# A change to a kernel

A Trainium2 kernel in raw Bass. Each change is traced through the code before it is run; then its result is given, and at the end why.

## The inputs

From the reference program:

~~~python
D_MODEL = 2048
BATCH = 1
SEQ = 256
DEPTH = 2
N_MIXERS = 3
EPS = 1e-6
SB_HEADS = 16
SB_HEAD_DIM = D_MODEL // SB_HEADS
SB_BLOCK = 128
GM_WIDTH = D_MODEL
GM_GROUPS = 16
GM_GROUP_DIM = GM_WIDTH // GM_GROUPS
GM_CHUNK = 128
RET_HEADS = 8
RET_QK_DIM = D_MODEL // RET_HEADS
RET_V_DIM = 2 * D_MODEL // RET_HEADS
RET_CHUNK = 128
ROPE_BASE = 10000.0
D_FF = -(-8 * D_MODEL // (3 * 256)) * 256
kernel_name = "hybrid_sb_gmlp_retention_trunk"
_drawn_inputs = setup_inputs
def setup_inputs(seed: int = 0) -> dict:
    key = jax.random.key(seed)
    ks = jax.random.split(key, 20)
    D, f32 = D_MODEL, jnp.float32
    n_sb = len(range(0, DEPTH, N_MIXERS))
    n_gm = len(range(1, DEPTH, N_MIXERS))
    n_ret = len(range(2, DEPTH, N_MIXERS))
    def w(k, shape, fan_in):
        return jax.random.normal(k, shape, f32) * (fan_in ** -0.5)
    def gain(k, shape):
        return 1.0 + 0.02 * jax.random.normal(k, shape, f32)
    return {
        "x": jax.random.normal(ks[0], (BATCH, SEQ, D), f32),
        "sb_norm": gain(ks[1], (n_sb, D)),
        "sb_w_qkv": w(ks[2], (n_sb, D, 3 * D), D),
        "sb_w_o": w(ks[3], (n_sb, D, D), D),
        "gm_norm": gain(ks[4], (n_gm, D)),
        "gm_w_in": w(ks[5], (n_gm, D, 2 * GM_WIDTH), D),
        "gm_v_norm": gain(ks[6], (n_gm, GM_WIDTH)),
        "gm_w_s": w(ks[7], (n_gm, GM_GROUPS, GM_CHUNK, GM_CHUNK), GM_CHUNK),
        "gm_b_s": 1.0 + 0.1 * jax.random.normal(ks[8], (n_gm, GM_GROUPS, GM_CHUNK), f32),
        "gm_w_o": w(ks[9], (n_gm, GM_WIDTH, D), GM_WIDTH),
        "ret_norm": gain(ks[10], (n_ret, D)),
        "ret_w_qkvg": w(ks[11], (n_ret, D, 6 * D), D),
        "ret_gn": gain(ks[12], (n_ret, 2 * D)),
        "ret_w_o": w(ks[13], (n_ret, 2 * D, D), 2 * D),
        "ffn_norm": gain(ks[14], (DEPTH, D)),
        "ffn_w_gate_up": w(ks[15], (DEPTH, D, 2 * D_FF), D),
        "ffn_w_down": w(ks[16], (DEPTH, D_FF, D), D_FF),
        "final_norm": gain(ks[17], (D,)),
    }
def setup_inputs(seed=0):
    import zlib
    import numpy as np
    out = dict(_drawn_inputs(seed))
    spreads = {}
    factors = {'sb_norm': 3.363,
     'gm_norm': 4.231,
     'gm_v_norm': 24.365,
     'ffn_norm': 3.083,
     'final_norm': 7.972,
     'gm_b_s': 2.741}
    for name, (base, spread) in spreads.items():
        noise = np.random.default_rng([zlib.crc32(name.encode()), seed]).standard_normal(out[name].shape)
        drawn = base * np.exp(spread * noise) if base else spread * noise
        out[name] = __import__('jax').numpy.asarray(drawn.astype(out[name].dtype))
    for name, factor in factors.items():
        out[name] = (out[name] * factor).astype(out[name].dtype)
    return out
~~~

## The kernel

This version passes the check below. Parts that the changes do not touch are left out, as marked.

~~~python
import concourse.bass as bass
from concourse import mybir
from contextlib import ExitStack
def hybrid_trunk(nc, x, sb_norm, sb_w_qkv, sb_w_o, gm_norm, gm_w_in, gm_v_norm, gm_w_s, gm_b_s, gm_w_o,
                 ffn_norm, ffn_w_gate_up, ffn_w_down, final_norm, out):
    f32 = mybir.dt.float32
    f32r = mybir.dt.float32r
    bf16 = mybir.dt.bfloat16
    ALU = mybir.AluOpType
    ACT = mybir.ActivationFunctionType
    AX = mybir.AxisListType
    P = 128
    Q = 32
    S, D = x.shape
    RT = S // P
    F = ffn_w_down.shape[1]
    CH = 512
    KD = D // P
    KF = F // P
# ... lines 20 to 25 stand in the diff
    SB_SCALE = float(DH) ** -0.5
    RING = 4
    LEAD = 3
    KP = 2
    PD = KD // KP
    PF = KF // KP
    assert PD % RING == 0 and 2 * PF % RING == 0
    AT_QKV = 0
    AT_SBO = AT_QKV + 3 * ND * PD
    AT_UP = [AT_SBO + ND * PD, 0]
    AT_DOWN = [AT_UP[0] + 2 * NF * PD, 0]
# ... lines 37 to 39 left out
    AT_DOWN[1] = AT_UP[1] + 2 * NF * PD
# ... lines 41 to 46 left out
    with ctx:
        def sb(name, shape, dt=f32):
            return ctx.enter_context(nc.sbuf_tensor(name, shape, dt))
        def sem(name):
            return ctx.enter_context(nc.semaphore(name))
# ... lines 52 to 55 left out
        w_hi = sb("w_hi", [P, RING, KP, CH], f32r)
        w_lo = sb("w_lo", [P, RING, KP, CH], f32r)
        gate = sb("gate", [P, RT, CH])
        res = sb("res", [P, RT, CH])
        gain_bc = sb("gain_bc", [P, D])
# ... lines 61 to 66 left out
        junk = sb("junk", [P, RT, CH], bf16)
        sumsq = sb("sumsq", [P, 5, RT, ND])
        total = sb("total", [P, 6, RT])
        rstd = sb("rstd", [P, 6, RT])
# ... lines 71 to 77 left out
        assert (R0 - nc.lookup_mloc(w_hi).addr) % CH == 0
        HB = KF * S * 4
        def at(name, offset, shape, dt=f32):
            return nc.alloc_sbuf_tensor_at(name, shape, dt, offset=R0 + offset)
        hid_hi = at("hid_hi", 0, [P, KF, S], f32r)
        hid_lo = at("hid_lo", HB, [P, KF, S], f32r)
        rows_first = at("rows_first", 0, [KD, P])
        FREE = KD * S * 4
# ... lines 86 to 104 stand in the diff
        vn = at("vn", HB + FREE, [P, RT, D])
        wsT = at("wsT", HB + FREE + RT * D * 4, [P, KD, P])
        ws_raw = at("ws_raw", FREE, [P, KD, P])
        u_s = at("u_s", FREE + KD * P * 4, [P, RT, CH])
        ws_cur = at("ws_cur", FREE + KD * P * 4 + CB, [P, TC, P])
        acc = ctx.enter_context(nc.psum_tensor("acc", [P, 2 * RT * CH], f32))
        tp = [ctx.enter_context(nc.psum_tensor(f"tp{i}", [P, TC * S], f32)) for i in range(2)]
        raw_loaded = [sem(f"raw_loaded{i}") for i in range(RING)]
        hi_ready, lo_ready, used = sem("hi_ready"), sem("lo_ready"), sem("used")
        consts_filled, consts_ready = sem("consts_filled"), sem("consts_ready")
        first_loaded, rows_loaded = sem("first_loaded"), sem("rows_loaded")
        rows_turned, cols_ready = sem("rows_turned"), sem("cols_ready")
        x_loaded = [sem(f"x_loaded{c}") for c in range(ND)]
        x0_rest_loaded, w0_half_loaded = sem("x0_rest_loaded"), sem("w0_half_loaded")
        half_hi, half_lo, warm_filled = sem("half_hi"), sem("half_lo"), sem("warm_filled")
        n_turned = [sem(f"n{m}_turned") for m in range(4)]
        n_hi = [sem(f"n{m}_hi") for m in range(4)]
        n_lo = [sem(f"n{m}_lo") for m in range(4)]
# ... lines 123 to 133 stand in the diff
        f_res = [sem(f"f_res{i}") for i in range(2)]
        f_turned = [sem(f"f_turned{i}") for i in range(2)]
        f_hi = [sem(f"f_hi{i}") for i in range(2)]
        f_lo = [sem(f"f_lo{i}") for i in range(2)]
        vgain_loaded, fgain_loaded, ws_loaded = sem("vgain_loaded"), sem("fgain_loaded"), sem("ws_loaded")
        ws_turned, wsT_ready, gelu_ready, stats_ready = (sem("ws_turned"), sem("wsT_ready"), sem("gelu_ready"),
                                                         sem("stats_ready"))
        vn_step, vn_ready, ws_cur_ready, mixed_ready = (sem("vn_step"), sem("vn_ready"), sem("ws_cur_ready"),
# ... lines 142 to 149 stand in the diff
            return base // RING + it * (per // RING) + p // RING + 1
        def acc_at(chunk, rt):
            return acc[:, bass.ds(half(chunk) * (RT * CH) + rt * CH, CH)]
        def acc_both(chunk):
# ... lines 154 to 157 left out
        def _(sp):
            def load_x(cs, done):
                sp.dma_start(h[:, :, cs], x[:, cs].rearrange("(r p) n -> p r n", p=P)).then_inc(done, 16)
            def load(base, it, per, p, src, k0):
                if not (base == 0 and isinstance(it, int) and it == 0 and p < RING):
                    sp.wait_ge(lo_ready, base + it * per + p - RING + 1)
                sp.dma_start(raw[:, p % RING], src[:, k0:k0 + KP, :]).then_inc(raw_loaded[p % RING], 16)
            qkv = sb_w_qkv[0].rearrange("(k p) n -> p k n", p=P)
            def qkv_body(j, first):
                for sec in range(3):
                    src = qkv[:, :, bass.ds(j * CH + sec * D, CH)]
                    for p in range(PD):
                        if first and sec == 0 and p == 0:
                            sp.dma_start(raw[:, 0, 0:KP // 2], src[:, 0:KP // 2, :]).then_inc(w0_half_loaded, 16)
                            load_x(slice(0, CH // 2), x_loaded[0])
                            sp.dma_start(raw[:, 0, KP // 2:KP], src[:, KP // 2:KP, :]).then_inc(raw_loaded[0], 16)
# ... lines 174 to 178 left out
            def square(base, w, first=0):
                src = w.rearrange("(k p) n -> p k n", p=P)
# ... lines 181 to 183 left out
            def ffn(layer):
                up = ffn_w_gate_up[layer].rearrange("(k p) n -> p k n", p=P)
                with sp.Fori(0, NF) as i:
                    for sec in range(2):
                        src = up[:, :, bass.ds(i * CH + sec * F, CH)]
# ... lines 189 to 191 left out
                with sp.Fori(0, ND // 2) as i:
                    for cc in range(2):
                        src = down[:, :, bass.ds(i * (2 * CH) + cc * CH, CH)]
# ... lines 195 to 205 left out
            for sec in range(2):
                with sp.Fori(0, ND) as c:
                    for p in range(PD):
                        load(AT_GMI + sec * ND * PD, c, PD, p, w_in[:, :, bass.ds(c * CH + (1 - sec) * D, CH)], p * KP)
# ... lines 210 to 220 stand in the diff
                         (minus_half[:, :], -0.5), (left[:, ZW:ZW + 2], 1.0)):
                nc.gpsimd.memset(t, v).then_inc(consts_filled, 1)
            pool.wait_ge(consts_filled, 6)
            def select(t, op, fill, base, pattern, mul):
# ... lines 225 to 231 left out
            for m, src in enumerate((ffn_norm[0], gm_norm[0], ffn_norm[1])):
                nc.gpsimd.dma_start(rows[m * KD:(m + 1) * KD, :],
                                    src.rearrange("(k p) -> k p", p=P)).then_inc(rows_loaded, 16)
            nc.gpsimd.dma_start(rows[3 * KD:4 * KD, :], gm_b_s[0]).then_inc(rows_loaded, 16)
            def power(m):
                pool.wait_ge(n_total[m], 1)
                nc.gpsimd.tensor_tensor(out=rstd[:, m, :], in0=total[:, m, :], in1=minus_half[:, :],
                                        op=ALU.pow).then_inc(n_rstd[m], 1)
            power(0)
            nc.gpsimd.dma_start(gain_bc[:, :], gm_v_norm[0:1, :].to_broadcast([P, D])).then_inc(vgain_loaded, 16)
            power(1)
            pool.wait_ge(used, AT_GMI)
# ... lines 244 to 254 left out
        def _(act):
# ... lines 256 to 264 left out
            def turned_gained(m, c, seen):
                act.wait_ge(n_turned[m], seen)
                for k in range(TC):
                    last = nc.scalar.activation(tile(xT_hi, c * TC + k),
                                                tp[0 if m or half(c) == 0 else 1][:, k * S:(k + 1) * S], ACT.Copy,
                                                scale=cols[:, bass.ds(c * TC + (m * KD + k), 1)])
                last.then_inc(n_hi[m], 1)
            def x_tiles_gained(ks, seen):
                act.wait_ge(n_turned[0], seen)
                for k in ks:
                    nc.scalar.activation(tile(xT_hi, k), tp[half(k // TC)][:, (k % TC) * S:(k % TC + 1) * S], ACT.Copy,
                                         scale=cols[:, k:k + 1]).then_inc(n_hi[0], 1)
            def split_half(p, n, done):
                ks = slice(n * KP // 2, (n + 1) * KP // 2)
                nc.scalar.activation(w_hi[:, p, ks], raw[:, p, ks], ACT.Copy).then_inc(done, 1)
            def squares(m, c, src):
                for r in range(RT):
                    last = nc.scalar.activation(junk[:, r], src[:, r], ACT.Square,
                                                accum_out=sumsq[:, m, r, bass.ds(c, 1)])
                last.then_inc(n_sq[m], 1)
            def carry(which, m, c):
                act.wait_ge(res_ready[which], c + 1)
                nc.scalar.activation(h[:, :, bass.ds(c * CH, CH)], res[:, :, :], ACT.Copy)
                squares(m, c, res)
# ... lines 289 to 291 left out
            def q_or_k(j, sec, dst, done, t_end):
                act.wait_ge(used, AT_QKV + j * (3 * PD) + t_end)
                if not isinstance(j, int):
                    act.wait_ge(qk_turned, j * 2 - 1 + sec)
# ... lines 296 to 334 stand in the diff
            nc.scalar.activation(cols[:, 0:KD], tp[1][:, 0:KD], ACT.Copy).then_inc(cols_ready, 1)
            act.wait_ge(cols_ready, 1)
            x_tiles_gained((0, 1), 1)
            act.wait_ge(raw_loaded[0], 16)
# ... lines 339 to 346 left out
            def qkv_round(j, with_attention):
                for t in range(3 * PD):
# ... lines 349 to 351 left out
                    if not with_attention:
                        if 3 <= t < 3 + ND:
                            c = t - 3
                            if c:
                                act.wait_ge(n_sq[0], c)
                            squares(0, c, h[:, :, c * CH:(c + 1) * CH])
                        if t == 6:
                            act.wait_ge(rows_turned, 2)
                            nc.scalar.activation(cols[:, KD:5 * KD], tp[0][:, 0:4 * KD],
                                                 ACT.Copy).then_inc(cols_ready, 1)
                    if t == PD - 1:
                        if not with_attention:
                            act.wait_ge(n_rstd[0], 1)
                        q_or_k(j, 0, q_s, q_out, PD)
# ... lines 366 to 372 stand in the diff
            with act.Fori(1, ND) as j:
                qkv_round(j, True)
            g = ND - 1
# ... lines 376 to 388 stand in the diff
                if s == 2 * PD - 1:
                    norm_chunk(0, 1, 0)
            def residual_rest(which, m, base, first):
                with act.Fori(first, ND) as c:
                    for p in range(PD):
                        ahead(base, c, PD, p)
                        if p == 1:
# ... lines 396 to 399 left out
            def gate_silu(layer, i):
                act.wait_ge(used, AT_UP[layer] + PD + i * (2 * PD))
                for r in range(RT):
                    last = nc.scalar.activation(gate[:, r], acc_at(0, r), ACT.Silu,
                                                scale=rstd[:, 1 + 2 * layer, r:r + 1])
                last.then_inc(gate_ready[layer], 1)
            def hidden_high(layer, i):
                act.wait_ge(f_turned[layer], i + 1)
                nc.scalar.activation(hid_hi[:, bass.ds(i * TC, TC), :],
                                     tp[1][:, :].rearrange("p (k t) -> p k t", k=TC), ACT.Copy).then_inc(f_hi[layer], 1)
# ... lines 410 to 461 left out
            def y_high(c):
                act.wait_ge(y_turned, c + 1)
                nc.scalar.activation(hid_hi[:, bass.ds(c * TC, TC), :],
                                     tp[0][:, :].rearrange("p (k t) -> p k t", k=TC), ACT.Copy).then_inc(y_hi, 1)
# ... lines 466 to 474 left out
                u_chunk(c, True)
            for p in range(PD):
                ahead(AT_GMO, 0, PD, p)
                if p == 1:
# ... lines 479 to 492 stand in the diff
                    if t == PD and it == 0:
# ... lines 494 to 507 stand in the diff
                dve.wait_ge(hi_ready, base + it * per + p + 1)
                nc.vector.tensor_tensor(w_lo[:, p % RING], raw[:, p % RING], w_hi[:, p % RING].bitcast(f32),
                                        ALU.subtract).then_inc(lo_ready, 1)
            def ahead(base, it, per, p):
                if not (base == AT_DOWN[1] and isinstance(it, int) and base + it * per + p + LEAD >= PIECES):
# ... lines 513 to 521 left out
            def x_tiles_low(ks):
                for k in ks:
                    dve.wait_ge(n_hi[0], k // 2 * 2 + 2)
                    nc.vector.scalar_tensor_tensor(
                        out=tile(xT_lo, k), in0=tp[half(k // TC)][:, (k % TC) * S:(k % TC + 1) * S],
                        scalar=cols[:, k:k + 1], in1=tile(xT_hi, k).bitcast(f32), op0=ALU.mult,
                        op1=ALU.subtract).then_inc(n_lo[0], 1)
            def split_half(p, n, ready, seen, done):
                ks = slice(n * KP // 2, (n + 1) * KP // 2)
                dve.wait_ge(ready, seen)
                nc.vector.tensor_tensor(w_lo[:, p, ks], raw[:, p, ks], w_hi[:, p, ks].bitcast(f32),
                                        ALU.subtract).then_inc(done, 1)
            def turn_res(p, ready, seen, done):
# ... lines 535 to 543 left out
                if p == 5:
                    last.then_inc(done, 1)
            def mean_square(m, seen):
                dve.wait_ge(n_sq[m], seen)
                nc.vector.tensor_reduce(out=total[:, m, :], in_=sumsq[:, m], op=ALU.add, axis=AX.X).then_inc(n_step[m], 1)
                dve.wait_ge(n_step[m], 1)
                nc.vector.tensor_scalar(total[:, m, :], total[:, m, :], 1.0 / D, EPS, ALU.mult,
                                        ALU.add).then_inc(n_total[m], 1)
            def add_residual(which, chunk, seen, dst):
# ... lines 553 to 570 stand in the diff
                units = ((0, 1), (2,), (3,), (4,), (5,), (6,), (7,))[(t - 1) % PD]
                if t % PD == 1:
                    dve.wait_ge(ready, j + 1)
                for n in units:
                    for b in (2 * (n % 2), 2 * (n % 2) + 1):
                        a = n // 2
                        last = nc.vector.transpose(
                            dst[b * Q:(b + 1) * Q, :, :].rearrange("p k (r q t) -> p k r q t", r=RT, q=4)[:, :, :, a],
# ... lines 579 to 588 stand in the diff
                nc.vector.tensor_tensor_scan(left[:, ZW - 1::-1], keep[:, ZW - 1::-1], stop[:, ZW - 1::-1], 1.0,
                                             ALU.mult, ALU.max).then_inc(scan_ready, 1)
                dve.wait_ge(scan_ready, n)
                nc.vector.tensor_tensor(prob[:, :], take[:, :], left[:, 1:ZW + 1], ALU.mult).then_inc(prod_ready, 1)
                dve.wait_ge(prod_ready, n)
                for b in (0, 2):
                    last = nc.vector.tensor_tensor(prob[:, b * P:(b + 1) * P], prob[:, b * P:(b + 1) * P], below[:, :],
                                                   ALU.mult)
                last.then_inc(prob_ready, 1)
            def o_low(g, i):
                dve.wait_ge(o_hi, g * HG + (i + 1))
# ... lines 600 to 617 stand in the diff
            x_tiles_low((0, 1))
            split_half(0, 1, hi_ready, 1, lo_ready)
            x_tiles_low((2, 3))
            split_half(1, 0, half_hi, 2, half_lo)
            split_half(1, 1, hi_ready, 2, lo_ready)
# ... lines 623 to 626 left out
            def qkv_round(j, with_attention):
                for t in range(3 * PD):
                    if t in (1, 2) and not with_attention:
                        x_tiles_low(range((t + 1) * TC, (t + 2) * TC))
                    ahead(AT_QKV, j, 3 * PD, t)
                    if t == 6 and not with_attention:
                        mean_square(0, ND)
                    if with_attention:
# ... lines 635 to 658 stand in the diff
                if s == 2 * PD - 2:
                    add_residual(0, 0, AT_SBO + 2 * PD - 1, res[:, :, :])
                if s == 2 * PD - 1:
                    gained_low(1, 0, 1)
                    dve.wait_ge(n_sq[1], 1)
                    add_residual(0, 1, AT_SBO + 2 * PD, res[:, :, :])
            def residual_rest(which, m, base, first):
                with dve.Fori(first, ND) as c:
                    for p in range(PD):
                        ahead(base, c, PD, p)
                        turn_res(p, res_ready[which], c, n_turned[m])
                        if p == 7:
                            gained_low(m, c - 1, c)
                        if p == PD - 1:
                            dve.wait_ge(n_sq[m], c)
                            add_residual(which, c, base + PD + c * PD, res[:, :, :])
            residual_rest(0, 1, AT_SBO, 2)
            def up_out(layer, i):
                dve.wait_ge(used, AT_UP[layer] + 2 * PD + i * (2 * PD))
# ... lines 678 to 763 left out
            def gated(c):
                dve.wait_ge(mixed_ready, c + 1)
                dve.wait_ge(gelu_ready, c + (ND + 1))
                for r in range(RT):
                    for g in range(TC):
                        cs = slice(g * P, (g + 1) * P)
# ... lines 770 to 806 left out
            for p in range(PD):
                ahead(AT_GMO, 0, PD, p)
                if p == 1:
                    y_low(ND - 1)
                if p == PD - 1:
                    add_residual(2, 0, AT_GMO + PD, res[:, :, :])
# ... lines 813 to 818 stand in the diff
                    last = nc.vector.tensor_tensor(h[:, r, c * CH:(c + 1) * CH], h[:, r, c * CH:(c + 1) * CH],
                                                   gain_bc[:, c * CH:(c + 1) * CH], ALU.mult)
                last.then_inc(gained, 1)
            for it in range(ND // 2):
                for t in range(2 * PF):
                    c = 2 * it + t // PF
                    ahead(AT_DOWN[1], it, 2 * PF, t)
                    if it == 0 and t < PD:
                        turn_hidden(1, NF - 1, t)
                    if it == 0 and t == PD + 1:
# ... lines 829 to 861 stand in the diff
                if first and p < 2:
                    pe.wait_ge(half_lo, p + 1)
                else:
                    pe.wait_ge(lo_ready, base + it * per + p + 1)
                for k in range(KP):
                    kt = k0 + k
                    if first:
                        if p == 0 and k == KP // 2:
                            turn_x0(1, x0_rest_loaded)
                        if p < 2 and k == KP // 2:
                            pe.wait_ge(lo_ready, p + 1)
                        pe.wait_ge(n_lo[0], kt + 1)
                    for r in range(RT):
                        rs = slice(r * P, (r + 1) * P)
                        dst = acc_at(chunk, r)
# ... lines 877 to 880 left out
                last.then_inc(used, 1)
# ... lines 882 to 889 left out
            def turn_x(c):
# ... lines 891 to 895 left out
                turn(tp[c % 2], h[:, :, c * CH:(c + 1) * CH]).then_inc(n_turned[0], 1)
# ... lines 897 to 903 left out
            def warm_up(n):
                pe.wait_ge(warm_filled, 1)
                for _ in range(n):
                    nc.tensor.matmul(acc[:, 0:CH], junk[:, 0, 0:P], junk[:, 0, :], start=True, stop=True)
            def scores(g, i):
                if i == 0:
                    pe.wait_ge(qkT_ready, g * 2 + 2)
                    pe.wait_ge(v_out, g + 1)
                else:
                    pe.wait_ge(sig_ready, g * HG + i)
                for r in range(RT):
# ... lines 915 to 923 stand in the diff
                if i:
                    pe.wait_ge(pT_ready, g * HG + i)
                for b in range(3):
                    last = nc.tensor.transpose(tp[0][:, CH + b * P:CH + (b + 1) * P], prob[:, b * P:(b + 1) * P],
                                               ident[:, :])
                last.then_inc(pT_turned, 1)
            def values(g, i):
                pe.wait_ge(pT_ready, g * HG + (i + 1))
                if i >= 2:
                    pe.wait_ge(o_lo, g * HG + (i - 1))
# ... lines 934 to 952 stand in the diff
                        t = sec * PD + p
                        if p == 0 and (with_attention or sec == 2):
                            pe.wait_ge((k_out, v_out, q_out)[sec], j + (1 if sec == 2 else 0))
                        piece(AT_QKV, j, 3 * PD, t, j * 3 + sec, p * KP, KD, xT_hi, xT_lo,
                              first=not with_attention and sec == 0)
                        if not with_attention and t < 3:
                            turn_x(1 + t)
                        if not with_attention and t == 5:
# ... lines 961 to 974 left out
            pe.wait_ge(k_out, ND)
            for s, (c, p) in enumerate(SBO_PAIR):
                if p * KP >= (ND - 1) * TC and c == 0:
                    pe.wait_ge(o_lo, p * KP + KP)
                elif s == 0:
                    pe.wait_ge(o_lo, (ND - 1) * HG)
                if p == 0 and c == 1:
                    pe.wait_ge(v_out, ND)
                piece(AT_SBO, 0, 2 * PD, s, c, p * KP, KD, hid_hi, hid_lo)
                for i in range(HG):
                    if s == 6 + 2 * i:
                        values(g, i)
                    if s == 4 + 2 * i:
                        turn_prob(g, i)
                for i in range(HG):
                    if s == 2 + 2 * i:
                        scores(g, i)
            pe.wait_ge(res_ready[0], 1)
            turn(tp[0], res).then_inc(n_turned[1], 1)
            def residual_rest(which, base, hi, lo, first):
                with pe.Fori(first, ND) as c:
                    for p in range(PD):
                        piece(base, c, PD, p, c, p * KP, KD, hi, lo)
                    pe.wait_ge(res_ready[which], c)
            residual_rest(0, AT_SBO, hid_hi, hid_lo, 2)
            def ffn_up(layer, which):
                m = 1 + 2 * layer
                for t in range(2 * PD):
# ... lines 1003 to 1006 left out
                    if t == 1:
                        pe.wait_ge(res_ready[which], ND)
                        turn(tp[0], res).then_inc(n_turned[m], 1)
# ... lines 1010 to 1067 left out
            for p in range(PD):
                if p * KP % TC == 0:
                    pe.wait_ge(y_lo, p * KP // TC + 1)
                piece(AT_GMO, 0, PD, p, 0, p * KP, KD, hid_hi, hid_lo)
                if p == 1:
                    pe.wait_ge(y_ready, ND)
                    turn(tp[0], res).then_inc(y_turned, 1)
# ... lines 1075 to 1082 stand in the diff
                    if t == PF and it == 0:
                        pe.wait_ge(f_res[1], NF)
                    if t == PF and it > 0:
                        pe.wait_ge(res_ready[3], it * 2)
# ... lines 1087 to 1107 stand in the diff
def kernel(**inputs):
    import numpy as _np
    import concourse.bacc as _bacc
    from concourse import mybir as _mybir
# ... lines 1112 to 1127 left out
~~~

## The check

Each version is built for the chip and then run in the instruction-level simulator with its race detector on. The run must end, and the outputs must be finite and agree with the reference within bounds. A version can fail by a data race, a semaphore race, a deadlock, NaN or inf, wrong values, a read of memory that it has not written, or a refusal by the build. The simulator fills memory that was never written with NaN and refuses most reads of bytes that still belong to an earlier tile. The race detector takes semaphore waits and drains, with what follows from them, as order. Queue order serves between TensorE's matmuls and transposes, except in the row-tile case below; on another engine it does not order a compute instruction's write after an earlier compute instruction's read, whatever the distance. It also counts as data races, when nothing orders them, two engines on one PSUM bank and 32-partition quadrant, reads included; two matmuls from different row tiles of one tiling mode into one bank and quadrant; and two Pool instructions in which different Q7 cores both read or both write the same 16 partitions, the cores being counted from each operand's start partition. A wait on an engine's compute instruction covers its earlier compute instructions. Most reads of SBUF or PSUM bytes last written under another tensor's name are refused, padding included.

## Change 1, to the kernel above

~~~diff
--- before.py
+++ after.py
@@ -20,6 +20,7 @@
     ND = D // CH
     NF = F // CH
     TC = CH // P
+    A = (D - CH) // 2
     HEADS, DH = 16, D // 16
     HG = TC
     EPS = 1e-6
@@ -86,19 +87,15 @@
         CB = RT * CH * 4
         q_s = at("q_s", FREE, [P, RT, CH])
         k_s = at("k_s", FREE + CB, [P, RT, CH])
-        v_hi = at("v_hi", FREE + 2 * CB, [P, RT, CH], f32r)
-        qT_hi = at("qT_hi", FREE + 3 * CB, [P, HG, S], f32r)
-        kT_hi = at("kT_hi", FREE + 4 * CB, [P, HG, S], f32r)
-        v_lo = at("v_lo", HB + FREE + 2 * CB, [P, RT, CH], f32r)
-        qT_lo = at("qT_lo", HB + FREE + 3 * CB, [P, HG, S], f32r)
-        kT_lo = at("kT_lo", HB + FREE + 4 * CB, [P, HG, S], f32r)
+        v_f = at("v_f", FREE + 2 * CB, [P, RT, CH])
+        qT = at("qT", FREE + 3 * CB, [P, HG, S])
+        kT = at("kT", FREE + 4 * CB, [P, HG, S])
         ZW = 3 * P
         ZB = ZW * 4
         keep = at("keep", FREE + 5 * CB, [P, ZW])
         take = at("take", FREE + 5 * CB + ZB, [P, ZW])
         prob = at("prob", FREE + 5 * CB + 2 * ZB, [P, ZW])
-        probT_hi = at("probT_hi", FREE + 5 * CB + 3 * ZB, [P, ZW], f32r)
-        probT_lo = at("probT_lo", HB + FREE + 5 * CB, [P, ZW], f32r)
+        probT = at("probT", FREE + 5 * CB + 3 * ZB, [P, ZW])
         left = at("left", FREE + 5 * CB + 4 * ZB, [P, ZW + 2])
         q_t = at("q_t", HB + FREE, [P, HG, S])
         k_t = at("k_t", HB + FREE + CB, [P, HG, S])
@@ -123,11 +120,11 @@
         n_sq = [sem(f"n{m}_sq") for m in range(5)]
         n_step, n_total, n_rstd = ({m: sem(f"n{m}_{what}") for m in (0, 1, 2, 3, 5)}
                                    for what in ("step", "total", "rstd"))
-        q_out, k_out, v_high, v_out = sem("q_out"), sem("k_out"), sem("v_high"), sem("v_out")
-        qk_turned, qkT_high, qkT_ready = sem("qk_turned"), sem("qkT_high"), sem("qkT_ready")
+        q_out, k_out, v_out = sem("q_out"), sem("k_out"), sem("v_out")
+        qk_turned, qkT_ready = sem("qk_turned"), sem("qkT_ready")
         z_ready, sig_ready = sem("z_ready"), sem("sig_ready")
         scan_ready, prod_ready, prob_ready = sem("scan_ready"), sem("prod_ready"), sem("prob_ready")
-        pT_turned, pT_high, pT_ready = sem("pT_turned"), sem("pT_high"), sem("pT_ready")
+        pT_turned, pT_ready = sem("pT_turned"), sem("pT_ready")
         o_ready, o_hi, o_lo = sem("o_ready"), sem("o_hi"), sem("o_lo")
         res_ready = [sem(f"res_ready{i}") for i in range(4)]
         gate_ready = [sem(f"gate_ready{i}") for i in range(2)]
@@ -142,8 +139,9 @@
                                                         sem("mixed_ready"))
         y_ready, y_turned, y_hi, y_lo = sem("y_ready"), sem("y_turned"), sem("y_hi"), sem("y_lo")
         first_rows = sem("first_rows")
-        gained, total_r = sem("gained"), [sem("total_r0"), sem("total_r1")]
-        step_r, rstd_r = [sem("step_r0"), sem("step_r1")], [sem("rstd_r0"), sem("rstd_r1")]
+        gained, part_step, part_ready = sem("gained"), sem("part_step"), sem("part_ready")
+        last_gained, total_r = sem("last_gained"), [sem("total_r0"), sem("total_r1")]
+        rstd_r = [sem("rstd_r0"), sem("rstd_r1")]
         out_r0, out_act, out_dve, stored = sem("out_r0"), sem("out_act"), sem("out_dve"), sem("stored")
         block = ctx.enter_context(nc.Block())
         def fills(base, it, per, p):
@@ -210,11 +208,11 @@
             square(AT_GMO, gm_w_o[0])
             ffn(1)
             o = out.rearrange("(r p) n -> p r n", p=P)
-            for done, r, cs in ((out_r0, 0, slice(0, D)), (out_dve, 1, slice(0, D // 2)),
-                                (out_act, 1, slice(D // 2, D))):
-                sp.wait_ge(done, 1)
+            for done, n, r, cs in ((out_r0, 1, 0, slice(0, D)), (out_dve, 1, 1, slice(0, A)),
+                                   (out_act, 1, 1, slice(A, D - CH)), (out_dve, 2, 1, slice(D - CH, D))):
+                sp.wait_ge(done, n)
                 sp.dma_start(o[:, r, cs], h[:, r, cs]).then_inc(stored, 16)
-            sp.wait_ge(stored, 16 * 3)
+            sp.wait_ge(stored, 16 * 4)
         @block.gpsimd
         def _(pool):
             for t, v in ((ident[:, :], 0.0), (below[:, :], 1.0), (upto[:, :], 1.0), (stop[:, :], 1.0),
@@ -296,39 +294,39 @@
                 for r in range(RT):
                     last = nc.scalar.activation(dst[:, r], acc_at(j * 3 + sec, r), ACT.Copy, scale=rstd[:, 0, r:r + 1])
                 last.then_inc(done, 1)
-            def qkT_highs(g, second):
+            def qkT_copy(g, second):
                 act.wait_ge(qk_turned, g * 2 + (1 + second))
-                dst = kT_hi if second else qT_hi
-                nc.scalar.activation(dst[:, :, :], (k_t if second else q_t)[:, :, :], ACT.Copy).then_inc(qkT_high, 1)
-            def v_highs(j):
+                nc.scalar.activation((kT if second else qT)[:, :, :], (k_t if second else q_t)[:, :, :],
+                                     ACT.Copy).then_inc(qkT_ready, 1)
+            def v_scaled(j):
                 act.wait_ge(used, AT_QKV + j * (3 * PD) + 3 * PD)
                 for r in range(RT):
-                    last = nc.scalar.activation(v_hi[:, r], acc_at(j * 3 + 2, r), ACT.Copy, scale=rstd[:, 0, r:r + 1])
-                last.then_inc(v_high, 1)
+                    last = nc.scalar.activation(v_f[:, r], acc_at(j * 3 + 2, r), ACT.Copy, scale=rstd[:, 0, r:r + 1])
+                last.then_inc(v_out, 1)
             def sigmoids(g, i):
                 act.wait_ge(z_ready, g * HG + (i + 1))
                 nc.scalar.activation(keep[:, :], tp[0][:, 0:ZW], ACT.Sigmoid, scale=-SB_SCALE)
                 nc.scalar.activation(take[:, :], tp[0][:, 0:ZW], ACT.Sigmoid, scale=SB_SCALE).then_inc(sig_ready, 1)
-            def probT_high(g, i):
+            def probT_copy(g, i):
                 act.wait_ge(pT_turned, g * HG + (i + 1))
-                nc.scalar.activation(probT_hi[:, :], tp[0][:, CH:CH + ZW], ACT.Copy).then_inc(pT_high, 1)
+                nc.scalar.activation(probT[:, :], tp[0][:, CH:CH + ZW], ACT.Copy).then_inc(pT_ready, 1)
             def o_high(g, i):
                 act.wait_ge(o_ready, g * HG + (i + 1))
                 nc.scalar.activation(tile(hid_hi, g * HG + i), tp[1][:, (i % 2) * CH:(i % 2) * CH + S],
                                      ACT.Copy).then_inc(o_hi, 1)
             def attention(g, t):
                 if t == 1:
-                    qkT_highs(g, 0)
+                    qkT_copy(g, 0)
                 if t == 3:
-                    qkT_highs(g, 1)
+                    qkT_copy(g, 1)
+                for i in range(HG):
+                    if t == 5 + 4 * i:
+                        sigmoids(g, i)
                 for i in range(HG):
                     if t == 9 + 4 * i:
                         o_high(g, i)
                     if t == 7 + 4 * i:
-                        probT_high(g, i)
-                for i in range(HG):
-                    if t == 5 + 4 * i:
-                        sigmoids(g, i)
+                        probT_copy(g, i)
             act.wait_ge(w0_half_loaded, 16)
             split_half(0, 0, half_hi)
             act.wait_ge(rows_turned, 1)
@@ -366,7 +364,7 @@
                     if t == 2 * PD - 1:
                         q_or_k(j, 1, k_s, k_out, 2 * PD)
                     if t == 3 * PD - 1:
-                        v_highs(j)
+                        v_scaled(j)
                     if with_attention:
                         attention(j - 1, t)
             qkv_round(0, False)
@@ -376,13 +374,13 @@
             for s in range(2 * PD):
                 ahead(AT_SBO, 0, 2 * PD, s)
                 if s == 0:
-                    qkT_highs(g, 0)
-                    qkT_highs(g, 1)
+                    qkT_copy(g, 0)
+                    qkT_copy(g, 1)
                 for i in range(HG):
                     if s == 6 + 2 * i:
                         o_high(g, i)
                     if s == 4 + 2 * i:
-                        probT_high(g, i)
+                        probT_copy(g, i)
                 for i in range(HG):
                     if s == 2 + 2 * i:
                         sigmoids(g, i)
@@ -479,14 +477,14 @@
                     y_high(ND - 1)
             residual_rest(2, 3, AT_GMO, 1)
             ffn_up(1)
+            def mean_squares(r, c):
+                return nc.scalar.activation(junk[:, r], h[:, r, c * CH:(c + 1) * CH], ACT.Square, scale=float(D) ** -0.5,
+                                            accum_out=sumsq[:, 4, r, c:c + 1])
             def final_squares(c):
                 act.wait_ge(res_ready[3], c + 1)
-                squares(4, c, h[:, :, c * CH:(c + 1) * CH])
-            def last_squares():
                 for r in range(RT):
-                    act.wait_ge(res_ready[3], ND + r)
-                    nc.scalar.activation(junk[:, r], h[:, r, (ND - 1) * CH:ND * CH], ACT.Square,
-                                         accum_out=sumsq[:, 4, r, ND - 1:ND]).then_inc(n_sq[4], 1)
+                    last = mean_squares(r, c)
+                last.then_inc(n_sq[4], 1)
             for it in range(ND // 2):
                 for t in range(2 * PF):
                     ahead(AT_DOWN[1], it, 2 * PF, t)
@@ -494,14 +492,13 @@
                         hidden_high(1, NF - 1)
                     if t == PF - 1:
                         final_squares(2 * it)
-                    if t == 2 * PF - 1:
-                        if it == 0:
-                            final_squares(1)
-                        else:
-                            last_squares()
+                    if t == 2 * PF - 1 and it == 0:
+                        final_squares(1)
+            for r in range(RT):
+                act.wait_ge(res_ready[3], ND + r)
+                mean_squares(r, ND - 1).then_inc(n_sq[4], 1)
             act.wait_ge(rstd_r[1], 1)
-            act.wait_ge(gained, ND + 1)
-            nc.scalar.activation(h[:, 1, D // 2:], h[:, 1, D // 2:], ACT.Copy, scale=rstd[:, 4, 1:2]).then_inc(out_act, 1)
+            nc.scalar.activation(h[:, 1, A:D - CH], h[:, 1, A:D - CH], ACT.Copy, scale=rstd[:, 4, 1:2]).then_inc(out_act, 1)
         @block.vector
         def _(dve):
             def split(base, it, per, p):
@@ -553,18 +550,6 @@
                 dve.wait_ge(used, seen)
                 nc.vector.tensor_tensor(dst, acc_both(chunk), h[:, :, bass.ds(chunk * CH, CH)],
                                         ALU.add).then_inc(res_ready[which], 1)
-            def v_lows(j):
-                dve.wait_ge(v_high, j + 1)
-                for r in range(RT):
-                    last = nc.vector.scalar_tensor_tensor(out=v_lo[:, r], in0=acc_at(j * 3 + 2, r),
-                                                          scalar=rstd[:, 0, r:r + 1], in1=v_hi[:, r].bitcast(f32),
-                                                          op0=ALU.mult, op1=ALU.subtract)
-                last.then_inc(v_out, 1)
-            def qkT_lows(g, second):
-                dve.wait_ge(qkT_high, g * 2 + (1 + second))
-                dst, high = (kT_lo, kT_hi) if second else (qT_lo, qT_hi)
-                nc.vector.tensor_tensor(dst[:, :, :], (k_t if second else q_t)[:, :, :],
-                                        high[:, :, :].bitcast(f32), ALU.subtract).then_inc(qkT_ready, 1)
             def turn_qk(j, t):
                 second = t > 2 * PD
                 src, dst, ready = (k_s, k_t, k_out) if second else (q_s, q_t, q_out)
@@ -579,10 +564,6 @@
                             src[a * Q:(a + 1) * Q, :, :].rearrange("p r (k q c) -> p k r q c", k=TC, q=4)[:, :, :, b])
                 if t % PD == PD - 1:
                     last.then_inc(qk_turned, 1)
-            def probT_lows(g, i):
-                dve.wait_ge(pT_high, g * HG + (i + 1))
-                nc.vector.tensor_tensor(probT_lo[:, :], tp[0][:, CH:CH + ZW], probT_hi[:, :].bitcast(f32),
-                                        ALU.subtract).then_inc(pT_ready, 1)
             def break_stick(g, i):
                 n = g * HG + (i + 1)
                 dve.wait_ge(sig_ready, n)
@@ -600,18 +581,12 @@
                 nc.vector.tensor_tensor(tile(hid_lo, g * HG + i), tp[1][:, (i % 2) * CH:(i % 2) * CH + S],
                                         tile(hid_hi, g * HG + i).bitcast(f32), ALU.subtract).then_inc(o_lo, 1)
             def attention(g, t):
-                if t == 1:
-                    qkT_lows(g, 0)
-                if t == 3:
-                    qkT_lows(g, 1)
+                for i in range(HG):
+                    if t == 5 + 4 * i:
+                        break_stick(g, i)
                 for i in range(HG):
                     if t == 9 + 4 * i:
                         o_low(g, i)
-                    if t == 7 + 4 * i:
-                        probT_lows(g, i)
-                for i in range(HG):
-                    if t == 5 + 4 * i:
-                        break_stick(g, i)
             nc.vector.memset(junk[:, :, :], 0.0).then_inc(warm_filled, 1)
             split_half(0, 0, half_hi, 1, half_lo)
             dve.wait_ge(cols_ready, 1)
@@ -635,24 +610,15 @@
                         attention(j - 1, t)
                     if t > PD and t % PD:
                         turn_qk(j, t)
-                    if t == 3 * PD - 1:
-                        if not with_attention:
-                            dve.wait_ge(n_rstd[0], 1)
-                        v_lows(j)
             qkv_round(0, False)
             with dve.Fori(1, ND) as j:
                 qkv_round(j, True)
             g = ND - 1
             for s in range(2 * PD):
                 ahead(AT_SBO, 0, 2 * PD, s)
-                if s == 0:
-                    qkT_lows(g, 0)
-                    qkT_lows(g, 1)
                 for i in range(HG):
                     if s == 6 + 2 * i:
                         o_low(g, i)
-                    if s == 4 + 2 * i:
-                        probT_lows(g, i)
                 for i in range(HG):
                     if s == 2 + 2 * i:
                         break_stick(g, i)
@@ -813,6 +779,11 @@
             residual_rest(2, 3, AT_GMO, 1)
             ffn_up(1)
             dve.wait_ge(fgain_loaded, 16)
+            def part_mean_square():
+                nc.vector.tensor_reduce(out=total[:, 4, :], in_=sumsq[:, 4, :, 0:ND - 1], op=ALU.add,
+                                        axis=AX.X).then_inc(part_step, 1)
+                dve.wait_ge(part_step, 1)
+                nc.vector.tensor_scalar(total[:, 4, :], total[:, 4, :], EPS, None, ALU.add).then_inc(part_ready, 1)
             def gain_final(c):
                 dve.wait_ge(n_sq[4], c + 1)
                 for r in range(RT):
@@ -829,33 +800,38 @@
                         hidden_low(1, NF - 1)
                     if t % PF == 1 and c:
                         gain_final(c - 1)
+                    if t == PF + 2 and it > 0:
+                        part_mean_square()
                     if t % PF == PF - 1 and c < ND - 1:
                         add_residual(3, c, AT_DOWN[1] + (c + 1) * PF, h[:, :, c * CH:(c + 1) * CH])
             last_cs = slice((ND - 1) * CH, ND * CH)
             def last_add(r):
                 nc.vector.tensor_tensor(h[:, r, last_cs], acc_at(ND - 1, r), h[:, r, last_cs],
                                         ALU.add).then_inc(res_ready[3], 1)
-            def last_mean_square(r):
+                dve.wait_ge(res_ready[3], ND + r)
+                nc.vector.tensor_tensor(res[:, r], h[:, r, last_cs], gain_bc[:, last_cs],
+                                        ALU.mult).then_inc(last_gained, 1)
+            def last_rstd(r):
                 dve.wait_ge(n_sq[4], ND + r)
-                nc.vector.tensor_reduce(out=total[:, 4, r:r + 1], in_=sumsq[:, 4, r], op=ALU.add,
-                                        axis=AX.X).then_inc(step_r[r], 1)
-                dve.wait_ge(step_r[r], 1)
-                nc.vector.tensor_scalar(total[:, 4, r:r + 1], total[:, 4, r:r + 1], 1.0 / D, EPS, ALU.mult,
+                nc.vector.tensor_tensor(total[:, 4, r:r + 1], sumsq[:, 4, r, ND - 1:ND], total[:, 4, r:r + 1],
                                         ALU.add).then_inc(total_r[r], 1)
-                nc.vector.tensor_tensor(h[:, r, last_cs], h[:, r, last_cs], gain_bc[:, last_cs],
-                                        ALU.mult).then_inc(gained, 1)
-            dve.wait_ge(first_rows, ND // 2)
+                dve.wait_ge(rstd_r[r], 1)
+            def scaled(dst, src, r):
+                return nc.vector.tensor_scalar(dst, src, rstd[:, 4, r:r + 1], None, ALU.mult)
+            dve.wait_ge(part_ready, 1)
+            dve.wait_ge(gained, ND - 1)
+            dve.wait_ge(first_rows, 1)
             last_add(0)
-            last_mean_square(0)
+            last_rstd(0)
+            dve.wait_ge(last_gained, 1)
+            scaled(h[:, 0, 0:D - CH], h[:, 0, 0:D - CH], 0)
+            scaled(h[:, 0, last_cs], res[:, 0], 0).then_inc(out_r0, 1)
             dve.wait_ge(used, PIECES)
             last_add(1)
-            dve.wait_ge(rstd_r[0], 1)
-            dve.wait_ge(gained, ND)
-            nc.vector.tensor_scalar(h[:, 0], h[:, 0], rstd[:, 4, 0:1], None, ALU.mult).then_inc(out_r0, 1)
-            last_mean_square(1)
-            dve.wait_ge(rstd_r[1], 1)
-            nc.vector.tensor_scalar(h[:, 1, 0:D // 2], h[:, 1, 0:D // 2], rstd[:, 4, 1:2], None,
-                                    ALU.mult).then_inc(out_dve, 1)
+            last_rstd(1)
+            scaled(h[:, 1, 0:A], h[:, 1, 0:A], 1).then_inc(out_dve, 1)
+            dve.wait_ge(last_gained, 2)
+            scaled(h[:, 1, last_cs], res[:, 1], 1).then_inc(out_dve, 1)
         @block.tensor
         def _(pe):
             def piece(base, it, per, p, chunk, k0, K, hi, lo, first=False):
@@ -915,9 +891,7 @@
                     keys = (r + 1) * P
                     dst = tp[0][:, r * P:r * P + keys]
                     rs = slice(r * P, (r + 1) * P)
-                    nc.tensor.matmul(dst, qT_hi[:, i, rs], kT_hi[:, i, 0:keys], start=True, stop=False)
-                    nc.tensor.matmul(dst, qT_hi[:, i, rs], kT_lo[:, i, 0:keys], start=False, stop=False)
-                    last = nc.tensor.matmul(dst, qT_lo[:, i, rs], kT_hi[:, i, 0:keys], start=False, stop=True)
+                    last = nc.tensor.matmul(dst, qT[:, i, rs], kT[:, i, 0:keys], start=True, stop=True)
                 last.then_inc(z_ready, 1)
             def turn_prob(g, i):
                 pe.wait_ge(prob_ready, g * HG + (i + 1))
@@ -934,19 +908,17 @@
                 o = tp[1][:, (i % 2) * CH:(i % 2) * CH + S]
                 hs = slice(i * P, (i + 1) * P)
                 for n, (dst, cs) in enumerate(((o, slice(0, 2 * P)), (o[:, P:2 * P], slice(2 * P, 3 * P)))):
-                    nc.tensor.matmul(dst, v_hi[:, n, hs], probT_hi[:, cs], start=(n == 0), stop=False)
-                    nc.tensor.matmul(dst, v_hi[:, n, hs], probT_lo[:, cs], start=False, stop=False)
-                    last = nc.tensor.matmul(dst, v_lo[:, n, hs], probT_hi[:, cs], start=False, stop=(n == 1))
+                    last = nc.tensor.matmul(dst, v_f[:, n, hs], probT[:, cs], start=(n == 0), stop=(n == 1))
                 last.then_inc(o_ready, 1)
             def attention(g, t):
+                for i in range(HG):
+                    if t == 5 + 4 * i:
+                        scores(g, i)
                 for i in range(HG):
                     if t == 9 + 4 * i:
                         values(g, i)
                     if t == 7 + 4 * i:
                         turn_prob(g, i)
-                for i in range(HG):
-                    if t == 5 + 4 * i:
-                        scores(g, i)
             def qkv_round(j, with_attention):
                 for sec in range(3):
                     for p in range(PD):
@@ -1075,8 +1047,9 @@
             pe.wait_ge(gelu_ready, 2 * ND)
             residual_rest(2, AT_GMO, hid_hi, hid_lo, 1)
             ffn_up(1, 2)
+            ROWWISE = 2 * PF - RING
             for it in range(ND // 2):
-                for t in range(2 * PF - 2):
+                for t in range(2 * PF if it == 0 else ROWWISE):
                     p = t % PF
                     if t == PF - 2 and it == 0:
                         pe.wait_ge(f_lo[1], NF)
@@ -1087,21 +1060,22 @@
                     piece(AT_DOWN[1], it, 2 * PF, t, t // PF, p * KP, KF, hid_hi, hid_lo)
                     if t == PF + 2:
                         pe.wait_ge(res_ready[3], it * 2 + 1)
-                for r in range(RT):
-                    rs = slice(r * P, (r + 1) * P)
-                    dst = acc_at(1, r)
-                    for t in (2 * PF - 2, 2 * PF - 1):
-                        if r == 0:
-                            pe.wait_ge(lo_ready, AT_DOWN[1] + it * (2 * PF) + t + 1)
-                        for k in range(KP):
-                            kt = (t - PF) * KP + k
-                            nc.tensor.matmul(dst, hid_hi[:, kt, rs], w_hi[:, t % RING, k], start=False, stop=False)
-                            nc.tensor.matmul(dst, hid_hi[:, kt, rs], w_lo[:, t % RING, k], start=False, stop=False)
-                            last = nc.tensor.matmul(dst, hid_lo[:, kt, rs], w_hi[:, t % RING, k], start=False,
-                                                    stop=(kt == KF - 1))
-                        if r == RT - 1:
-                            last.then_inc(used, 1)
+            it = ND // 2 - 1
+            for r in range(RT):
+                rs = slice(r * P, (r + 1) * P)
+                dst = acc_at(1, r)
+                for t in range(ROWWISE, 2 * PF):
                     if r == 0:
+                        pe.wait_ge(lo_ready, AT_DOWN[1] + it * (2 * PF) + t + 1)
+                    for k in range(KP):
+                        kt = (t - PF) * KP + k
+                        nc.tensor.matmul(dst, hid_hi[:, kt, rs], w_hi[:, t % RING, k], start=False, stop=False)
+                        nc.tensor.matmul(dst, hid_hi[:, kt, rs], w_lo[:, t % RING, k], start=False, stop=False)
+                        last = nc.tensor.matmul(dst, hid_lo[:, kt, rs], w_hi[:, t % RING, k], start=False,
+                                                stop=(kt == KF - 1))
+                    if r == RT - 1:
+                        last.then_inc(used, 1)
+                    elif t == 2 * PF - 1:
                         last.then_inc(first_rows, 1)
 _INS = ["x", "sb_norm", "sb_w_qkv", "sb_w_o", "gm_norm", "gm_w_in", "gm_v_norm", "gm_w_s", "gm_b_s", "gm_w_o",
         "ffn_norm", "ffn_w_gate_up", "ffn_w_down", "final_norm"]
~~~

### Trace

1. Hunks in order.
 - `A = (D - CH) // 2` = 768.
 - Attention buffers: hi/lo pairs for v, q, k and prob become single f32 `v_f`, `qT`, `kT`, `probT` at the old hi addresses.
 - Semaphores: `v_high`, `qkT_high`, `pT_high`, `step_r` go; `part_step`, `part_ready`, `last_gained` come.
 - SP: four stores instead of three.
 - ACT: it now increments `qkT_ready`, `v_out`, `pT_ready`; sigmoids move ahead of o_high and probT_copy; final squares are pre-scaled.
 - DVE: the three low-part helpers go; break_stick moves first; the final norm uses `res` and `total[:, 4]`.
 - PE: one f32 matmul per product; scores come before values; the last four down pieces run row-wise, in the last trip only.

2. Operands. With KD=16 and KP=2, PD is 8; KF=44, so PF is 22. `qT` and `kT` are both f32, and so are `v_f` and `probT`. Scores go to tp[0] columns 0:128 and 128:384, each `start=True, stop=True`. The second start clears bits in that bank, but nothing accumulates afterwards. Values: n=0 writes 256 columns with start, n=1 adds into `o[:, P:2 * P]` without it. The PSUM page says a matmul without `first_mm` adds where the bit is set, and n=0 set those bits. The sum is right, and `ACT.Copy` writes each f32 operand whole before its read.

3. Do PE's waits still protect the acc halves? v of round j is chunk 3j+2. `v_out` now follows ACT's read, and DVE no longer reads that chunk. The next use of the half is chunk 3j+4, sec 1 of the next round, which waits for `v_out` at j+1. In the output projection, chunk 1 waits `v_out` ND. Both readers that remain are counted.

4. Does `v_f` get overwritten under a reader? In round j, values(j-1, 3) run at t=21. ACT writes at t=23 after `used` reaches 24j+24, which comes from piece 23, later on PE. That wait covers the values matmuls.

5. qT and kT: ACT rewrites them at t=1 and 3 of round j. Their readers, scores(j-2, 0..3), ended at t=17 of round j-1, and ACT waited on `z_ready` in sigmoids for each. q_t and k_t: DVE rewrites them at t=9 and t=17 after `q_out` and `k_out` at j+1, which ACT posts at t=7 and 15, after its copies at t=1 and 3. First trip: round 0 posts `qk_turned` twice, which meets the waits for 1 and 2 with g=0.

6. The removed `pT_high` wait told DVE that PE had read `prob`. Can break_stick(1) overwrite `prob` under turn_prob(0)? It waits `sig_ready` 2; ACT's sigmoids(1) at t=9 follow probT_copy(0) at t=7, which waited `pT_turned`. The same order holds in the tail: at s=4 ACT does probT_copy(0), then sigmoids(1). From g to g+1, probT_copy(g, 3) at t=19 precedes the next t=5. That chain replaces the lost wait.

7. keep/take: sigmoids(1) overwrite them after break_stick(0) read them. ACT waits `z_ready` 2 from scores(1), t=9 on PE. turn_prob(0), t=7, waited `prob_ready` 1 before that, so `z_ready` carries it. In the tail, PE's first loop at s=4 does turn_prob(0), and scores(1) come in the second.

8. tp[1] across groups: `qkT_ready` formerly came from DVE after o_low(g-1, 3); now it comes from ACT. values(g, 0) would overwrite the bank of i=2, values(g, 1) that of i=3. But turn_prob(g, 0), before both on PE, waits for DVE's break_stick(g, 0), which follows o_low(g-1, 3) on DVE. Inside a group, `o_lo` at i-1 guards i≥2.

9. tp[0]: sigmoids read bank 0 and probT_copy reads bank 1. scores(1) wait `sig_ready` 1, and turn_prob(1) waits `pT_ready` 1, so neither bank has two engines. `probT` itself: copy(1) follows turn_prob(1) at t=11, after values(0) at t=9; in the tail values(0) precede turn_prob(1) within s=6.

10. Deadlock from the new order? At t=9, PE scores(1) need sigmoids(0) from t=5; ACT sigmoids(1) need scores(1); PE values(0) need probT_copy(0) from t=7; o_high(0), then o_low(0), follow. DVE break_stick(1) needs sigmoids(1) only. At t=11 turn_prob(1) needs break_stick(1). No edge points to a later step.

11. Last down pieces. ROWWISE is 40; pieces 40..43 take ring slots 0..3. Row 0 waits for all four splits with no new `used`; they need only pieces 36..39, done by the ordinary loop. The splits run LEAD=3 ahead, so DVE reaches the split of 43 at t=40 and has no add_residual for chunk 3 in its way. kt runs 36..43, joining piece 39 (34, 35). `first_rows` is posted once and awaited at 1; `used` gets its four increments in row 1. In trip 0, chunk 1 ends normally and DVE's add waits for 44 pieces.

12. Sums. `scale=float(D) ** -0.5` makes each square x²/D. part_mean_square at t=24 of the last trip follows gain_final(2) at t=23, which waited `n_sq[4]` 3, so columns 0..2 exist. EPS is added once, the last column later after `part_ready`. The result is mean plus EPS, as before. `n_sq[4]`: 3, then 4, then 5, matching ND+r.

13. Final writes. `res[:, r]` is written after `res_ready[3]` 4 or 5 and read after `last_gained` 1 or 2. Could an old reader of `res` remain? The hidden-chunk readers lie before hidden_high(1, NF-1) and hidden_low; the latter's wait line is left out, and the printed ACT side waits `f_turned`. `h[:, 0, last_cs]` is overwritten after `n_sq[4]` 4 (ACT's read) and `last_gained` 1 (DVE's own). Row 1 has 5 and 2.

14. ACT's last write, columns 768:1536 of row 1, lost `gained`. Its columns were gained by gain_final(1) and (2); DVE waits `gained` 3 before last_add(0), and ACT waited `res_ready[3]` 4. ACT's own earlier reads are covered by `rstd_r[1]`, which descends from `n_sq[4]` 5. DVE writes 0:768 and 1536:2048, disjoint. Bank use in last_add(0) is row 0's bank while PE writes row 1's.

15. Stores: `out_r0` is on the second scaled write of row 0 and covers the first. `out_dve` 1 and 2 come from one engine in order; four DMAs give 64. Columns 0:768, 768:1536 and 1536:2048 tile row 1.

16. The riskiest new access is break_stick writing `prob` without DVE's old wait; `act.wait_ge(pT_turned, g * HG + (i + 1))`, ahead of the next sigmoids, closes it. Second is tp[1] across groups, closed by `pe.wait_ge(prob_ready, g * HG + (i + 1))`. No fault was found on the printed lines, and f32 products lose no accuracy. The forecast is a pass.

Verdict before the run: it passes the check (chance of passing: 85 in 100).

### Result

The version passed the check. It also gave the right result on a Trainium2 chip.

## Why change 1 passed

A near version failed with a data race:

~~~text
RaceCondition: Single-core race (core 0)
WRITE(keep_57) without proper synchronization with prior op READ(keep_57) which is DVE instruction #312, but this WRITE is only synchronized with DVE instructions through #310.
Prior Instruction I-4095 : DVE TensorScalarPtr wait:S[sig_ready]>=13 out=[dt.float32@left_61_set+383:[[386, 128], [-1, 384]]] in=[dt.float32@keep_57_set+383:[[384, 128], [-1, 384]], 1, dt.float32@stop_set+383:[[384, 128], [-1, 384]]] op0=AluOpType.mult reverse0=False op1=AluOpType.max reverse1=False apply_transpose=False is_tensor_scalar_addr=False is_scalar_tensor_tensor=True is_tensor_tensor_scan=True negate_second_output=False  update:S[scan_ready]++1
[cut]
~~~

From that version to this one:

~~~diff
--- before.py
+++ after.py
@@ -378,11 +378,11 @@
                     qkT_copy(g, 1)
                 for i in range(HG):
-                    if s == 2 + 2 * i:
-                        sigmoids(g, i)
-                for i in range(HG):
                     if s == 6 + 2 * i:
                         o_high(g, i)
                     if s == 4 + 2 * i:
                         probT_copy(g, i)
+                for i in range(HG):
+                    if s == 2 + 2 * i:
+                        sigmoids(g, i)
                 if s == 2 * PD - 1:
                     norm_chunk(0, 1, 0)
@@ -618,9 +618,9 @@
                 ahead(AT_SBO, 0, 2 * PD, s)
                 for i in range(HG):
+                    if s == 6 + 2 * i:
+                        o_low(g, i)
+                for i in range(HG):
                     if s == 2 + 2 * i:
                         break_stick(g, i)
-                for i in range(HG):
-                    if s == 6 + 2 * i:
-                        o_low(g, i)
                 if s == 2 * PD - 2:
                     add_residual(0, 0, AT_SBO + 2 * PD - 1, res[:, :, :])
@@ -955,11 +955,11 @@
                 piece(AT_SBO, 0, 2 * PD, s, c, p * KP, KD, hid_hi, hid_lo)
                 for i in range(HG):
-                    if s == 2 + 2 * i:
-                        scores(g, i)
-                for i in range(HG):
                     if s == 6 + 2 * i:
                         values(g, i)
                     if s == 4 + 2 * i:
                         turn_prob(g, i)
+                for i in range(HG):
+                    if s == 2 + 2 * i:
+                        scores(g, i)
             pe.wait_ge(res_ready[0], 1)
             turn(tp[0], res).then_inc(n_turned[1], 1)
~~~

The easiest place to break is the reuse of `keep` in the projection tail. ACT's `sigmoids(g, 1)` rewrites what DVE's `break_stick(g, 0)` scans, and no wait of ACT's names that read directly.

At s == 4 PE runs `turn_prob(g, 0)` and then `scores(g, 1)`. The line `pe.wait_ge(prob_ready, g * HG + (i + 1))` therefore stands ahead of the `z_ready` increment that `sigmoids` awaits. ACT also runs `probT_copy(g, 0)`, with its wait on `pT_turned`, before `sigmoids(g, 1)`. Either path puts the whole of `break_stick(g, 0)` before the write.

The near version had `scores` and `sigmoids` first on both engines, so `z_ready` carried `sig_ready`, which ACT itself posts, and DVE's `lo_ready` for earlier weight pieces, but nothing of `break_stick(g, 0)`. The message's reader waits `sig_ready` >= 13, that is g = 3, i = 0: the tail. The unordered writer is likely `sigmoids(3, 1)`; DVE was known only through #310, and the scan is #312.

In the loop over j, `scores` may stand first within a t, because `turn_prob` of head i comes at 7 + 4i and `scores` of the next head at 9 + 4i. The rule, that waits and what follows from them give order, is the check's, stated with the task.

The trace in hindsight. The forecast was right. Step 7 decided it: in the tail "PE's first loop at s=4 does turn_prob(0), and scores(1) come in the second", which is the order that the near version lacks; step 6 gives the matching ACT order.

Step 13 rested on a left-out line for `res`, though printed waits close its PE and ACT readers: `dve.wait_ge(first_rows, 1)` covers PE's earlier reads, and the waits on `n_sq[4]` cover ACT's. Step 16's "f32 products lose no accuracy" was a guess; the run settles only that the values stay within the bounds. Step 16 named `prob` as riskiest, while the near failure was on `keep`; the same chain serves both.

To carry over. When heads of a pipeline are reordered across engines, check for each reused buffer, in the loop and again in the tail with its closer spacing, that the wait proving its last reader done still comes before the signal that releases the next writer, or on the writer's own engine before the write.
